# A change to a kernel

A Trainium2 kernel in raw Bass. Each change is traced through the code before it is run; then its result is given, and at the end why.

## The inputs

From the reference program:

~~~python
D_MODEL = 1024
BATCH = 1
SEQ = 512
DEPTH = 2
GRID_W = 64
CTX_LEN = 256
N_MIXERS = 2
N_GLA_LAYERS = (DEPTH + 1) // 2
N_MLA_LAYERS = DEPTH // 2
EPS = 1e-6
GLA_HEADS = 4
GLA_DK = D_MODEL // 2 // GLA_HEADS
GLA_DV = D_MODEL // GLA_HEADS
GLA_GATE_RANK = 16
GLA_GATE_NORMALIZER = 16.0
GLA_CHUNK = 64
GLA_IN = 2 * GLA_HEADS * GLA_DK + 2 * GLA_HEADS * GLA_DV
MLA_HEADS = 8
MLA_NOPE = 128
MLA_ROPE = 64
MLA_QK = MLA_NOPE + MLA_ROPE
MLA_V = 128
MLA_Q_RANK = 384
MLA_KV_RANK = 256
MLA_DOWN = MLA_Q_RANK + MLA_KV_RANK + MLA_ROPE
ROPE_THETA = 10000.0
ROPE_FREQS = MLA_ROPE // 4
Q_BLOCK = 128
D_FF = 2816
CONV_W = 3
HEAD_DIM = 64
SWA_Q_HEADS = 8
SWA_KV_HEADS = 2
WINDOW = 128
BLOCK = 128
DIFF_HEADS = 4
DIFF_QK_DIM = 64
DIFF_V_DIM = 2 * DIFF_QK_DIM
D_FF_2 = ((8 * D_MODEL // 3 + 127) // 128) * 128
CONV_WIDTH = 3
NEG = -1e30
SWA_Q = SWA_Q_HEADS * HEAD_DIM
SWA_KV = SWA_KV_HEADS * HEAD_DIM
DIFF_Q = DIFF_HEADS * 2 * DIFF_QK_DIM
DIFF_V = DIFF_HEADS * DIFF_V_DIM
def setup_inputs(seed=0):
    out = dict(first_inputs(seed))
    for name, value in second_inputs(seed + 1).items():
        if name != "x":
            out[name + "_2"] = value
    return out
def setup_inputs(seed=0):
    import zlib
    import numpy as np
    out = dict(_drawn_inputs(seed))
    spreads = {}
    factors = {'gla_gate_b': 4.126,
     'gla_out_norm': 4.358,
     'mla_q_lora_norm': 8.0,
     'mla_kv_lora_norm': 3.168,
     'mla_q_norm': 8.0,
     'mla_k_norm': 8.0,
     'ffn_conv_b': 3.029,
     'qn_a_2': 8.0,
     'kn_a_2': 8.0,
     'sink_2': 8.0,
     'qn_b_2': 5.516,
     'kn_b_2': 5.922,
     'lk2_2': 4.175,
     'subln_2': 3.916,
     'g_ffn_2': 3.25,
     'conv_b_2': 4.673}
    for name, (base, spread) in spreads.items():
        noise = np.random.default_rng([zlib.crc32(name.encode()), seed]).standard_normal(out[name].shape)
        drawn = base * np.exp(spread * noise) if base else spread * noise
        out[name] = __import__('jax').numpy.asarray(drawn.astype(out[name].dtype))
    for name, factor in factors.items():
        out[name] = (out[name] * factor).astype(out[name].dtype)
    return out
~~~

## The kernel

This version passes the check below. Parts that the changes do not touch are left out, as marked.

~~~python
from contextlib import ExitStack
import numpy as np
import concourse.bass as bass
from concourse import mybir
F32 = mybir.dt.float32
F32R = mybir.dt.float32r
I32 = mybir.dt.int32
ALU = mybir.AluOpType
ACT = mybir.ActivationFunctionType
AX = mybir.AxisListType
P = 128
D = 1024
DT = D // P
NX, NC_ = 512, 256
NT = NX + NC_
# ... lines 16 to 19 left out
FIRST_RAW = 3
# ... lines 21 to 41 left out
C_ID, C_ONE, C_BLK, C_LAM, C_SEL, C_FIX = 0, 128, 256, 384, 390, 392
# ... lines 43 to 84 left out
        self.sems, self.n, self.passed = sems, {k: 0 for k in sems}, []
    def at(self, name, lag=0, on=None):
        v = self.n[name] - lag
        return (self.sems[on or name], v) if v > 0 else None
    def next(self, name, by=1):
        self.n[name] += by
        return self.at(name)
    def out(self, name, by=1):
        self.n[name] += by
        self.passed = [*self.passed[-1:], self.at(name)]
        return self.sems[name], by
# ... lines 96 to 202 left out
def mla_specs(QN0, QR0, MK0, MV0):
    s = [dict(kind="norm", latent="q", k=3, dmas=2, segs=ONLY_X, half=True, dim=64, gain="qn_rope",
              dst=QR0 + j * NX, rope=QR0 + j * NX) for j in range(4)]
    s += [dict(kind="norm", latent="q", k=3, dmas=1, segs=ONLY_X, half=False, dim=P, gain="qn_nope",
               dst=QN0 + h * NX) for h in range(8)]
    s += [dict(kind="norm", latent="kv", k=2, dmas=1, segs=ALL, half=False, dim=P, gain="kn_nope",
               dst=MK0 + h * NT) for h in range(8)]
    return s
def second_specs(QA0, KA0, VA0, QB0, KB0, VB0):
    def normed(dst, gain, dmas=1):
        return dict(kind="norm", k=8, dmas=dmas, segs=ONLY_X, half=True, dim=64, gain=gain, dst=dst, rope=dst)
    def turned(dst, pitch):
        return dict(kind="turn", k=8, dmas=1, segs=ONLY_X, dst=dst, pitch=pitch)
    s = [normed(QA0 + j * NX, "qn_a", 2) for j in range(4)]
    s += [normed(KA0, "kn_a"), turned(VA0, P)]
    s += [normed(QB0 + m * NX, "qn_b") for m in range(4)]
    s += [normed(KB0 + m * NX, "kn_b") for m in range(4)]
    s += [turned(VB0 + m * P, NX) for m in range(4)]
    return s
def build(nc, A, out):
    ctx = ExitStack()
    with ctx:
        def sb(name, shape, dt=F32):
            return ctx.enter_context(nc.sbuf_tensor(name, shape, dt))
# ... lines 227 to 240 stand in the diff
        CS = sb("silu_c", [P, 2 * DT + 30])
        ADA_IN = sb("modulation_weights", [P, 1024])
        ST = sb("row_stats", [P, 64])
        DEC = sb("chunk_decay", [P, 2, 7 * NCH])
        LAM = sb("lambdas", [P, 8])
        G1S = sb("ones_gate", [P, DT])
        VT = sb("vectors", [P, N_VEC])
# ... lines 248 to 269 left out
        PS = ctx.enter_context(nc.psum_tensor("psum", [P, 8, 512], F32))
# ... lines 271 to 324 left out
        def in_two(at, pitch, first, then):
            return lambda j: at + j * pitch if j < first else then + (j - first) * pitch
# ... lines 327 to 360 left out
        def halves(ap):
            return ap.rearrange("p (a b) -> p a b", a=2)
        RS = X[:, 0:2, NX:NT]
        SCALED = [ADA_IN[:, 0:NX], ADA_IN[:, NX:2 * NX]]
        QA0, KA0, VA0, QB0, KB0, VB0, PT2, E2 = 8192, 10240, 10752, 11264, 13312, 15360, 17408, 19456
        names = """setup_dma x_in0 x_in1 x_in2 x_in3 x_in4 x_in5 x_in6 x_in7 pc_dma w_in0 w_in1 w_in2 w_in3 w_in4 w_in5 ada_in0 ada_in1 ada_in2 ada_in3 ada_in4 ada_in5 ada_in6 ada_in7 rows_in rows_silu block_in0 block_in1 block_in2 block_in3 late_in0 late_in1 out_dma w2_dma
            vt_in ready act_own dve_own w_hi w_lo lin_done free_a free_v
            tr_done cs_made ada_done ada_turned rows_made mod_made res_sq sq_added sum_done rs_made t_made h_hi h_done
# ... lines 369 to 375 stand in the diff
            if kind == 1:
                return v_("conv_w", l * 132 + tap * 44 + part * FT + half * FH + i)
            return v_("conv_w2", l * 66 + tap * FT + half * FH + i)
        def bias_col(kind, l, part, half, i):
# ... lines 380 to 413 left out
        def turned(h, v):
# ... lines 415 to 442 left out
        MLA_ROPES, ROPES, ROPE_LAG = 5, 13, 4
        MLA_TAILS = 20
        KPE_TURNED = f_(8448, NX)
        ROTATED = [ADA_IN[:, 0:NX], ADA_IN[:, NX:2 * NX]]
# ... lines 447 to 452 stand in the diff
        def one_over_sums(q):
            return f_(E2 + (1 + q // 2) * 1024 + 6 * P + q % 2 * P, P)
        def band_step(n):
            return 2 * (n - BAND) if BAND <= n < 18 else None
        def window(q):
            return max(0, q - 1), min(3, q + 1) - max(0, q - 1) + 1
        block = ctx.enter_context(nc.Block())
        const, weights = A["const"], A["weights"]
        NFIX = [C_FIX + i * PC for i in range(4)]
# ... lines 462 to 512 left out
        def _(pool):
            C = Counts(sems)
            pool.dma_start(CF[:, :], const[:, 0:C_FIX]).then_inc(*C.out("setup_dma", 16))
            def swap_rows(to, dst, landed):
                for row in range(2):
                    pool.dma_start(to[row:P:2, :], AF[1 - row:P:2, dst:dst + NX]).then_inc(*C.out(landed, 16))
            def swap(dst, made, turned):
                pool.wait_ge(sems["tail_made"], made)
# ... lines 521 to 526 stand in the diff
                    pool.wait_ge(sems["mod_made"], FIRST + b - 1)
                pool.dma_start(ada_block(b), A["ada"][b]).then_inc(*C.out(f"late_in{b % 2}", 16))
            pool.wait_ge(sems["kpe_made"], 1)
            swap_rows(KPE_TURNED, KPE0, "kpe_in")
            specs = mla_specs(QN0, QR0, MK0, MV0)
            for n in range(4):
                swap(specs[n]["rope"], n + 1, n)
            specs = second_specs(QA0, KA0, VA0, QB0, KB0, VB0)
# ... lines 535 to 547 stand in the diff
                for t in tiles:
                    if inside is None:
                        pe.wait_ge(sems["w_lo"], t + 1)
                    wait(pe, C.at(free, lag=slots - 1) if freed is None else freed or None)
                    C.n[free] += 1
                n_k = ROWS[tiles[0]]
                for k in range(n_k):
# ... lines 555 to 557 left out
                    for t in tiles:
                        if inside is not None and k == 0:
                            pe.wait_ge(sems["w_lo"], t + 1)
                        for a, (w, x) in enumerate(((w_hi(t), hi), (w_hi(t), lo), (w_lo(t), hi))):
                            for s, m in pieces(segs):
                                last = mm(lin_at(t, segs, slots, upper)[:, s:s + m], w[:, c], x(k, s, m),
# ... lines 564 to 574 left out
            def norm_sum(segs, at=None):
                dst = at if at is not None else ffn_sum(C.n["lin_done"]) if segs is ALL else PS[:, 4, :]
                pe.wait_ge(*C.next("sq_added", 6))
                for s, n in pieces(segs):
                    mm(dst[:, s:s + n], ones, SQSUM[:, s:s + n], start=True, stop=False)
                pe.wait_ge(*C.next("res_sq", 8))
                for s, n in pieces(segs):
                    last = mm(dst[:, s:s + n], ones, T[:, 5, s:s + n], start=False, stop=True)
# ... lines 583 to 585 left out
            def modulation(k):
# ... lines 587 to 589 left out
                for a in range(DT):
                    j = a % 4
                    last = mm(PS[32 * j:32 * j + 32, 6 + k % 2, 0:256], CS[:, 2 * a:2 * a + 32], ada_weights(k)[:, a * 256:(a + 1) * 256],
                              start=(a < 4), stop=(a >= 4))
                last.then_inc(*C.out("ada_done"))
            def turn_modulation(k):
                pe.wait_ge(sems["rows_made"], k + 1)
                for v in range(2):
                    last = mm(PS[:, 6 + k % 2, 256 + 2 * v:258 + 2 * v], mod_rows(k)[:, v * P:(v + 1) * P], CF[:, C_SEL:C_SEL + 2],
# ... lines 599 to 601 left out
            def first_sum():
                for k in (0, 1, 2, 3, 7):
# ... lines 604 to 607 left out
                    for s, n in pieces(ALL):
                        last = mm(pair(0)[:, s:s + n], ones, FIRST_SQ[k][:, s:s + n], start=(k == 0), stop=(k == 7))
# ... lines 610 to 620 left out
            linear(3, ALL, hi, lo, "free_a", 4, progress("h_done", 8), inside=ahead_of)
            def values_tile(u, c):
                t = C.n["lin_done"]
                pe.wait_ge(sems["w_lo"], t + 1)
                for r in range(NTT):
                    if c == 0:
                        if u == 0 and r == 4:
                            pe.wait_ge(*C.at("free_a", lag=1))
                        if u == 1 and r == 0:
                            pe.wait_ge(*C.at("free_a"))
# ... lines 631 to 633 left out
                    for k in range(2):
                        w = slice(k * NX, (k + 1) * NX)
                        h, l = hi(2 * c + k)[:, rows], lo(2 * c + k)[:, rows]
                        mm(gla_value_bank(u, r), h, w_hi(t)[:, w], start=(c == 0 and k == 0), stop=False)
                        mm(gla_value_bank(u, r), l, w_hi(t)[:, w], start=False, stop=False)
                        last = mm(gla_value_bank(u, r), h, w_lo(t)[:, w], start=False, stop=(c == 3 and k == 1))
# ... lines 640 to 667 left out
            pe.wait_ge(*C.at("free_a"))
# ... lines 669 to 688 left out
                def at(d, t):
                    return PS[:, d, t * P:(t + 1) * P] if t < 4 else PS[:, 2, d * 256 + (t - 4) * P:d * 256 + (t - 3) * P]
# ... lines 691 to 707 left out
            for h in range(GH):
                first = C.n["upd"]
# ... lines 710 to 715 left out
                def carried(j):
                    for d in range(2):
                        t = GLA_ORDER[d][j]
                        pe.wait_ge(sems["upd"], first + 2 * (j - 1) + d + 1)
# ... lines 720 to 781 left out
            class Tail:
                def __init__(self):
                    self.n = 0
                def stage2(self, spec, behind):
                    par = self.n % 2
                    self.n += 1
                    pe.wait_ge(*C.at("free_a", lag=behind))
# ... lines 789 to 830 left out
            specs = mla_specs(QN0, QR0, MK0, MV0)
# ... lines 832 to 845 left out
            def value_row(i):
# ... lines 847 to 849 left out
                if i < 4:
                    pe.wait_ge(*C.at("free_a", lag=int(i < 2)))
# ... lines 852 to 854 left out
                for k in range(2):
                    w = slice(k * NX, (k + 1) * NX)
                    rows_hi, rows_lo = r_(a + k * NT, P), r_(a + 1536 + k * NT, P)
                    mm(value_bank(i), rows_hi, w_hi(t)[:, w], start=(k == 0), stop=False)
                    mm(value_bank(i), rows_lo, w_hi(t)[:, w], start=False, stop=False)
                    last = mm(value_bank(i), rows_hi, w_lo(t)[:, w], start=False, stop=(k == 1))
# ... lines 861 to 864 left out
            pipeline(specs, lin, first_values)
            VM = AF[:, MV0:MV0 + 6 * D].rearrange("p (t v) -> p t v", v=D)
            first = C.n["nm_made"]
            def block_of(n):
                return 2 * (n // 8) + n % 2, n // 2 % 4
            def plain(n):
                h, q = block_of(n)
                if n >= 2:
                    pe.wait_ge(sems["e_made"], n - 1)
                for a, m in ((0, NX), (NX, NC_)):
                    mm(flat(2 + n % 2)[:, a:a + m], f_(QN0 + h * NX + q * P, P), f_(MK0 + h * NT + a, m), start=True, stop=False)
            def rotated(p):
                for a, m in ((0, NX), (NX, NC_)):
                    for n in (2 * p, 2 * p + 1):
                        h, q = block_of(n)
                        rows = slice(64 * (n % 2), 64 * (n % 2) + 64)
                        last = mm(flat(2 + n % 2)[:, a:a + m], AF[rows, QR0 + h // 2 * NX + q * P:QR0 + h // 2 * NX + (q + 1) * P],
                                  AF[rows, KPE0 + a:KPE0 + a + m], start=False, stop=True)
                last.then_inc(*C.out("sc_done"))
            def turn(n):
                pe.wait_ge(sems["p_made"], n + 1)
                if n:
                    pe.wait_ge(sems["pt_made"], n)
                for t in range(6):
                    last = pe.transpose(flat(0)[:, t * P:(t + 1) * P], E1[n % 4][:, t * P:(t + 1) * P], ident)
                last.then_inc(*C.out("tp_done"))
            def values(n):
                h, q = block_of(n)
                pe.wait_ge(sems["pt_made"], n + 1)
                if q == 0 and h >= 2:
                    pe.wait_ge(sems["y_done"], h - 1)
                for t in range(6):
                    last = mm(PS[:, 2 + h % 2, q * P:(q + 1) * P], VM[:, t, h * P:(h + 1) * P], PT1[n % 4][:, t * P:(t + 1) * P],
                              start=(t == 0), stop=(t == 5))
                if q == 3:
                    last.then_inc(*C.out("pv_done"))
# ... lines 901 to 922 left out
            for name in ("nm_made", "e_made", "p_made", "pt_made"):
                C.n[name] += 32
            residual(ONLY_X, hi_of(NX), lo_of(NX), progress("y_done", 8), 2, 4)
            ffn(ONLY_X)
            specs = second_specs(QA0, KA0, VA0, QB0, KB0, VB0)
# ... lines 928 to 930 left out
            for l in range(2):
                def sums():
                    norm_sum(ONLY_X)
                    pe.wait_ge(*C.next("lam_in"))
                    mm(PS[:, 5, 0:2], ones, ST[:, 32:34], start=True, stop=True).then_inc(*C.out("lam_sum"))
                first, t0 = C.n["free_a"], C.n["lin_done"]
                tails, turns, normed = C.n["tail_sum"], MLA_ROPES + ROPES * l, MLA_NORMS + 13 * l
                base, fed = C.n["nm_made"], C.n["y_done"]
                def taken_from(n):
                    if specs[n]["kind"] == "norm":
                        pe.wait_ge(sems["tail_rs"], normed + sum(s["kind"] == "norm" for s in specs[:n + 1]))
# ... lines 942 to 953 stand in the diff
                def scores(n):
                    if n >= 16:
                        return
                    j, q = n // 4, n % 4
# ... lines 958 to 961 left out
                    else:
                        pe.wait_ge(sems["nm_made"], base + n)
                    for hf in range(2):
                        last = mm(PS[:, 4 + hf, 0:n_k * P],
# ... lines 966 to 968 left out
                def turn(n):
# ... lines 970 to 973 left out
                    pe.wait_ge(sems["e_made" if n < SCALED_AFTER else "p_made"], base + n + 1)
                    if n:
                        pe.wait_ge(sems["pt_made"], base + n)
                    if 2 <= n <= SCALED_AFTER + 1:
                        pe.wait_ge(sems["factor_made"], SCALED_AFTER * l + n - 1)
                    for hf in range(2):
                        for t in range(n_k):
                            a = E2 + q * 1024 + hf * n_k * P + t * P
                            last = pe.transpose(PS[:, 6 + hf, t * P:(t + 1) * P], f_(a, P), ident)
                    if 1 <= n <= SCALED_AFTER:
                        pe.wait_ge(sems["p_made"], base + n)
                        last = pe.transpose(PS[:, 6, 3 * P:4 * P], one_over_sums((n - 1) % 4), ident)
                    last.then_inc(*C.out("tp_done"))
                def values(n):
# ... lines 988 to 991 left out
                    pe.wait_ge(sems["pt_made"], base + n + 1)
                    if q == 0 and j:
                        pe.wait_ge(sems["y_scaled"], 3 * l + j)
                    for t in range(n_k):
                        for hf in range(2):
                            a = PT2 + (q % 2) * 1024 + hf * n_k * P + t * P
                            last = mm(PS[64 * hf:64 * hf + 64, 2, q * P:(q + 1) * P],
                                      f_(VA0 + (lo_k + t) * P + 64 * hf, 64), f_(a, P), start=(t == 0), stop=(t == n_k - 1))
                    last.then_inc(*C.out("pv_done"))
                wide = base + 16
                def wide_scores(n):
# ... lines 1003 to 1005 left out
                    if n == 0:
                        pe.wait_ge(sems["nm_made"], wide)
                    elif n == 1:
                        pe.wait_ge(sems["pt_made"], wide)
                    else:
                        pe.wait_ge(sems["e_made"], wide + n - 1)
                    for c in range(2):
                        last = mm(PS[:, 4 + 2 * (n % 2) + c, :],
# ... lines 1014 to 1016 left out
                def between(n):
                    p = band_step(n)
                    def at(k):
                        if n == 0 and k == 3:
                            sums()
                        if p is not None:
                            if k == 0:
                                scores(p)
                            if k == 2:
                                turn(p - 1)
                            if k == 4:
                                values(p - 2)
# ... lines 1029 to 1035 stand in the diff
                        if p is not None:
                            if k == 6:
                                turn(p)
                            if k == 7:
                                values(p - 1)
                    return at
                ready = progress("raw_done", 8)
                for n in range(18):
                    linear(1, ONLY_X, raw_hi, raw_lo, "free_a", 2, ready if n == 0 else None, between(n), t0)
                for name in ("nm_made", "e_made", "p_made", "pt_made"):
                    C.n[name] += 16
                base = C.n["nm_made"]
                def turn(n):
                    pe.wait_ge(sems["p_made"], base + n + 1)
                    if n:
                        pe.wait_ge(sems["pt_made"], base + n)
                    else:
                        taken_from(17)
                    for t in range(4):
                        last = pe.transpose(PS[:, 0, t * P:(t + 1) * P], f_(E2 + n % 4 * 1024 + t * P, P), ident)
                    last.then_inc(*C.out("tp_done"))
                def values(n):
                    j, q = n // 4, n % 4
                    pe.wait_ge(sems["pt_made"], base + n + 1)
                    if j and (j < 3 or q == 0):
                        pe.wait_ge(*C.at("sub_rs"))
                    elif j == 0:
                        pe.wait_ge(sems["y_done"], fed + 4)
                    rows = slice(q * P, (q + 1) * P) if j == 3 else slice(0, NX)
                    for t in range(4):
                        last = mm(PS[:, 2, rows], VB[:, t, j * P:(j + 1) * P], PTB[:, t, rows], start=(t == 0), stop=(t == 3))
                    if q == 3:
                        last.then_inc(*C.out("pv_done"))
                def square_sum(j):
                    pe.wait_ge(*C.next("od_made"))
                    C.n["sub_rs"] += 1
                    mm(PS[:, 0 if j == 3 else 2, :], ones, T[:, 1, 0:NX], start=True, stop=True).then_inc(*C.out("sum_done"))
# ... lines 1073 to 1088 left out
                ready = progress("y_done", 4)
# ... lines 1090 to 1092 left out
                after = C.n["lin_done"]
                def last_block(k, t):
                    if k == 0 and t == after:
                        values(15)
                    if k == 0 and t == after + 2:
                        square_sum(3)
                for name in ("nm_made", "e_made", "p_made", "pt_made"):
                    C.n[name] += 16
                residual(ONLY_X, lambda k, a, n: hi2(k + 4, a, n), lambda k, a, n: lo2(k + 4, a, n), progress("y_done", 4), 3, 4, inside=last_block)
                ffn(ONLY_X, True)
        @block.scalar
        def _(act):
            C = Counts(sems)
            eps = CF[:, C_LAM + 5:C_LAM + 6]
            def step(out_, in_, func, signal, after=None, **kw):
                wait(act, after or C.before_last())
                act.activation(out_, in_, func, **kw).then_inc(*C.out(signal))
            def load_set(which):
                act.add_instruction(mybir.InstLoadActFuncSet(name=nc.get_next_instruction_name(), act_func_set_id=which))
            def inverse_root(dst, src, dim, signal):
                step(dst, src, ACT.Ln, "act_own", scale=1.0 / dim, bias=eps)
                step(dst, dst, ACT.Exp, signal, after=C.at("act_own"), scale=-0.5)
            def split_to(last):
                while C.n["w_hi"] <= min(last, N_TILES - 1):
                    t = C.n["w_hi"]
                    act.wait_ge(sems[f"w_in{t % N_IN}"], 16 * (t // N_IN + 1))
                    step(w_hi(t), raw(t), ACT.Copy, "w_hi")
            def ahead():
                t = C.n["lin_done"]
                C.n["lin_done"] += 1
                split_to(t + 2)
                if C.n["w_hi"] == t + 3 and t + 3 < N_TILES and FREED[t + 3] < t:
                    split_to(t + 3)
                return t
            def norm(segs, shift, dim=D, splits=((2, 2),)):
# ... lines 1128 to 1142 left out
            def up_norm(segs, shift):
# ... lines 1144 to 1148 left out
                for k in range(DT):
                    act.wait_ge(*C.next("t_made"))
                    for s in segs:
                        to = wide_of(0)(k, s[0], seg_n(s)) if segs is ALL else hi_of(NX)(k, s[0], seg_n(s))
                        step(to, T[:, (0, 1, 3)[k % 3], s[0]:s[1]], ACT.Identity,
                             "h_hi" if s is segs[-1] else "act_own", bias=shift(k, s))
                    if k in (2, 5, 7):
                        split_to(t + {2: 3, 5: 4, 7: 5}[k])
            def factor():
                load_set(LN_EXP_SET)
                act.wait_ge(*C.next("sum_done"))
                inverse_root(RS, halves(PS[:, 4, :]), D, "rs_made")
            def raw_high(m, segs, rows):
                for s in segs:
                    step(rows["part"](m, 0, s), X[:, m, s[0]:s[1]], ACT.Identity,
                         "act_own" if rows["shift"] or s is not segs[-1] else "raw_hi", scale=rows["gain"](m, s), bias=v_("zero"))
                if rows["shift"]:
                    step(rows["shift"](m, 0), rows["mod"](m), ACT.Copy, "raw_hi")
            def residual(segs, squares, rows=None):
                nt, added = width(segs), C.n["sq_added"]
                for m in range(8):
# ... lines 1170 to 1172 left out
                    else:
                        ahead()
# ... lines 1175 to 1191 left out
            def ffn_up(kind, l, half, segs):
                nt = width(segs)
                for i in range(FH):
                    raw = kind == 2
                    for part in range(2):
                        t = ahead()
# ... lines 1198 to 1201 left out
                        if kind == 1 or part == 0:
# ... lines 1203 to 1205 left out
                            elif half == 0 and 2 * i + part < FIRST_RAW:
# ... lines 1207 to 1210 left out
                                for s in segs:
                                    of = raw_shift(2 * i + part)
                                    step(src[:, s[0]:s[1]], src[:, s[0]:s[1]], ACT.Identity, "act_own",
# ... lines 1214 to 1216 left out
                            step(T[:, part, 0:nt], src, ACT.Identity, "u_made",
                                 after=C.at("act_own") if half == 0 and 2 * i + part < FIRST_RAW and kind == 1 else None,
# ... lines 1219 to 1225 left out
                    step(r_(act_row(i, nt), nt), T[:, 3, 0:nt], ACT.Copy, "act_hi")
# ... lines 1227 to 1244 left out
            def mod_shift(l, kind):
                base = l * 96 + (0 if kind == 0 else 24) * 2
                return lambda k, s: MOD[:, base + 2 * k + (0 if s is SEG_X else 1):base + 2 * k + (0 if s is SEG_X else 1) + 1]
            split_to(0)
# ... lines 1249 to 1254 stand in the diff
                for d in range(2):
                    step(to[d], work(d), ACT.Abs, "act_own")
                for d in range(2):
                    step(to[d], to[d], ACT.Exp, "act_own", scale=-1.0)
# ... lines 1259 to 1275 left out
            for m in range(25):
                t = ahead()
                if 9 <= m <= 16:
                    for r in range(NTT if m in (12, 16) else 0):
                        act.wait_ge(*(C.next("tr_done") if r < NTT - 1 else C.at("lin_done")))
                        step(f_(V0 + r * D + (m - 9) // 4 * NX, NX), gla_value_bank((m - 9) // 4, r), ACT.Copy, "vt_done")
# ... lines 1282 to 1286 left out
                if m == 0:
                    step(f_(Z1_0, NT), src, ACT.Identity, "free_a", bias=v_("gate_one"))
                elif m <= 8:
                    step(f_(QK0 + (m - 1) * NT, NT), src, ACT.Copy, "free_a")
                else:
                    step(f_(R0 + (m - 17) * NT, NT), src, ACT.Silu, "free_a")
# ... lines 1293 to 1309 left out
            def keys_turned(h):
                act.wait_ge(*C.next("kt_done"))
                for d in range(2):
                    step(gla_tile(h, 4 + d), work(d), ACT.Copy, "kt_made")
            def high(h):
                for v in range(2):
                    act.wait_ge(*C.next("gated"))
                    step(r_(y_tile(h, v), NT), GATED[v], ACT.Copy, "h_hi")
            def taken(h):
                act.wait_ge(*C.next("o_done"))
                for n in range(2):
                    step(T[:, 4 + n, :], PSF[:, n * NT:(n + 1) * NT], ACT.Copy, "o_taken")
            def squared_out():
                for t in range(NTT):
                    scrap = (SQSUM, T[:, 3])[t % 2][:, 512:768]
                    step(scrap, normed_piece(t), ACT.Square, "sq_made", after=C.at("o_taken") if t == 0 else None,
                         accum_out=ST[:, t:t + 1])
            def normed():
                step(ST[:, 8:8 + NTT], ST[:, 0:NTT], ACT.Ln, "act_own", after=C.at("sq_made"), scale=1.0 / 256, bias=eps)
                step(ST[:, 8:8 + NTT], ST[:, 8:8 + NTT], ACT.Exp, "act_own", after=C.at("act_own"), scale=-0.5)
                for t in range(NTT):
                    step(normed_piece(t), normed_piece(t), ACT.Identity, "on_made", after=C.at("act_own") if t == 0 else None,
# ... lines 1332 to 1370 left out
            def pipeline(specs, slots, latents):
                for n in range(len(specs) + 1):
# ... lines 1373 to 1385 left out
                    if n >= 1:
                        par, sp_ = (n - 1) % 2, specs[n - 1]
                        C.n["tail_sum"] += 1
                        if sp_["kind"] == "norm":
# ... lines 1390 to 1396 left out
            def squares(m):
                n_t, nt, base, _, _ = LATENTS[m]
                wait(act, C.at("free_a"))
# ... lines 1400 to 1404 left out
            def latent_high(m):
                n_t, nt, _, _, dst = LATENTS[m]
                for t in range(n_t):
                    act.wait_ge(*C.next("t_made"))
                    if m:
                        step(thirds(r_(dst + t * nt, nt)), KV_BUFS[t], ACT.Copy, "h_hi")
                    else:
                        step(r_(dst + t * nt, nt), T[:, 3 if t % 2 == 0 else 5, 0:nt], ACT.Copy, "h_hi")
            def latents(n):
# ... lines 1414 to 1419 left out
                if n == 20:
                    ahead()
                    value_row(0)
            def value_row(i):
                act.wait_ge(*value_ready(i))
                step(value_rows(i), value_bank(i), ACT.Copy, "v_even")
            for m in range(6):
                ahead()
                act.wait_ge(*C.next("down_taken"))
                segs = ONLY_X if m < 3 else ALL
                for s in segs:
                    part = down_latent(m)[:, s[0]:s[1]]
                    step(part, part, ACT.Identity, "free_a" if s is segs[-1] else "act_own",
# ... lines 1433 to 1443 left out
            def exps(n):
                b = n % 2
                act.wait_ge(*C.next("nm_made"))
                step(E1[n % 4], flat(2 + b), ACT.Exp, "e_made", scale=SC,
                     bias=ST[:, 16 * b + 1:16 * b + 2], accum_out=ST[:, 16 * b + 2:16 * b + 3])
            def turned(n):
                act.wait_ge(*C.next("tp_done"))
                step(PT1[n % 4], flat(0), ACT.Copy, "pt_made")
            def outputs(h):
                act.wait_ge(*C.next("pv_done"))
                step(r_(h * NX, NX), PS[:, 2 + h % 2, :], ACT.Copy, "y_hi")
            value_row(2)
            value_row(4)
            ahead()
# ... lines 1458 to 1462 left out
            for p in range(18):
                for s in (2 * p, 2 * p + 1):
                    if 2 <= s < 32:
                        exps(s)
                    if 2 <= s < 34:
                        turned(s - 2)
# ... lines 1469 to 1472 left out
            specs = second_specs(QA0, KA0, VA0, QB0, KB0, VB0)
            SC = 0.125
            for l in range(2):
# ... lines 1476 to 1478 left out
                ahead()
                tails, summed = C.n["tail_made"], C.n["tail_sum"]
                def squared(n):
                    act.wait_ge(*C.next("raw_scaled"))
# ... lines 1483 to 1488 stand in the diff
                    act.wait_ge(sems["tail_sum"], summed + n + 1)
                    if n >= 2:
                        act.wait_ge(sems["tail_made"], tails + n - 1)
                    inverse_root(T[:, 4 + n % 2, 0:NX], PS[:, 0, :], 64, "tail_rs")
                def exps(n):
# ... lines 1494 to 1496 left out
                    act.wait_ge(*C.next("nm_made"))
                    for hf in range(2):
                        e = f_(E2 + q * 1024 + hf * w, w)
                        step(e, e, ACT.Exp, "act_own", scale=-1.0, bias=ST[:, 16 * q + 4 + hf:16 * q + 5 + hf],
                             accum_out=ST[:, 16 * q + 8 + hf:16 * q + 9 + hf])
                    step(ST[:, 16 * q + 10:16 * q + 12], ST[:, 16 * q + 6:16 * q + 8], ACT.Exp, "e_made")
                def turned(n):
# ... lines 1504 to 1506 left out
                    act.wait_ge(*C.next("tp_done"))
                    step(f_(PT2 + n % 2 * 1024, 2 * w).rearrange("p (h k) -> p h k", h=2), PS[:, 6:8, 0:w], ACT.Copy, "pt_made")
                C.n["pv_done"] += SCALED_AFTER
                def factor_copied(n):
# ... lines 1511 to 1513 left out
                    if q == 0 and j >= 2:
                        act.wait_ge(sems["y_scaled"], 3 * l + j - 1)
                    step(FACTOR[j % 2][:, q * P:(q + 1) * P], PS[:, 6, 3 * P:4 * P], ACT.Copy, "factor_made")
                def outputs(j):
                    if j < 3:
                        act.wait_ge(*C.next("y_scaled"))
                        step(halves(r_(j * NX, NX)), NORMED, ACT.Copy, "y_hi")
                    else:
                        act.wait_ge(*C.next("pv_done", 4))
                        step(r_(j * NX, NX), PS[:, 2, :], ACT.Copy, "y_hi")
                def wide_exps(n):
                    q = n % 4
                    act.wait_ge(*C.next("nm_made"))
                    for c in range(2):
                        step(f_(E2 + q * 1024 + c * NX, NX), PS[:, 4 + 2 * (n % 2) + c, :], ACT.Exp,
                             "e_made" if c else "act_own", scale=SC, bias=ST[:, 16 * q + 4 + c:16 * q + 5 + c],
                             accum_out=ST[:, 16 * q + 8 + c:16 * q + 9 + c])
# ... lines 1531 to 1539 stand in the diff
                        factor_copied(p - 2)
                        tail_root(n - 1)
                    if p is not None:
                        turned(p)
                        exps(p + 1)
# ... lines 1545 to 1553 left out
                def turned(n):
                    act.wait_ge(*C.next("tp_done"))
                    step(PTB[:, :, n % 4 * P:(n % 4 + 1) * P], PS[:, 0, :].rearrange("p (t q) -> p t q", q=P),
                         ACT.Copy, "pt_made")
                def taken(j):
                    act.wait_ge(*C.next("pv_done"))
                    if j == 3:
                        step(T[:, 1, 0:NX], PS[:, 2, :], ACT.Square, "od_made")
                    step(T[:, 0, 0:NX], PS[:, 2, :], ACT.Copy, "act_own")
                    if j < 3:
                        step(T[:, 1, 0:NX], PS[:, 2, :], ACT.Square, "od_made")
# ... lines 1565 to 1567 left out
                def outputs(j):
                    act.wait_ge(*C.next("t_made"))
                    step(r_(j * NX + 4 * NX, NX), T[:, 3, 0:NX], ACT.Copy, "y_hi")
                for n in range(16):
                    if n % 2 == 0:
                        ahead()
                        C.n["free_v"] += 1
                    turned(n)
# ... lines 1576 to 1589 left out
        def _(dve):
            C = Counts(sems)
            def step(op, signal, *args, after=None, **kw):
                wait(dve, after or C.before_last())
                op(*args, **kw).then_inc(*C.out(signal))
            tt, stt, ts, cp = dve.tensor_tensor, dve.scalar_tensor_tensor, dve.tensor_scalar, dve.tensor_copy
            def split_to(last):
                while C.n["w_lo"] <= min(last, N_TILES - 1):
                    t = C.n["w_lo"]
                    dve.wait_ge(sems["w_hi"], t + 1)
                    step(tt, "w_lo", w_lo(t), raw(t), w_hi(t).bitcast(F32), ALU.subtract)
            def ahead():
                t = C.n["lin_done"]
                C.n["lin_done"] += 1
                split_to(t + 2)
                return t
            def up_norm(segs, gain, shift):
# ... lines 1607 to 1614 left out
                def taken(j):
# ... lines 1616 to 1618 left out
                    step(tt, "up_taken", halves(raw_taken_to(segs, j)), halves(src[:, 0:nt]), halves(T[:, 2, 0:nt]), ALU.mult)
                scaled(0)
                for k in range(DT):
# ... lines 1622 to 1624 left out
                    for s in segs:
                        hi, lo = [wide_of(n)(k, s[0], seg_n(s)) if segs is ALL else (hi_of, lo_of)[n](NX)(k, s[0], seg_n(s)) for n in range(2)]
                        step(stt, "h_done" if s is segs[-1] else "dve_own", lo,
                             T[:, (0, 1, 3)[k % 3], s[0]:s[1]], shift(k, s), hi.bitcast(F32), ALU.add, ALU.subtract)
# ... lines 1629 to 1855 left out
            def masked(h, fill):
# ... lines 1857 to 1873 left out
                halves = [T[:, d, :].rearrange("p (a n) -> p a n", a=2) for d in range(2)]
# ... lines 1875 to 2046 left out
            def probs(n):
                b = n % 2
                dve.wait_ge(*C.next("e_made"))
                step(dve.reciprocal, "dve_own", ST[:, 16 * b + 3:16 * b + 4], ST[:, 16 * b + 2:16 * b + 3])
                step(ts, "p_made", E1[n % 4], E1[n % 4], ST[:, 16 * b + 3:16 * b + 4], None, ALU.mult, after=C.at("dve_own"))
            def low(h):
                dve.wait_ge(*C.next("y_hi"))
# ... lines 2054 to 2079 left out
            specs = second_specs(QA0, KA0, VA0, QB0, KB0, VB0)
# ... lines 2081 to 2084 left out
            for l in range(2):
# ... lines 2086 to 2107 left out
                def probs(n):
                    e, s, w, _ = stats(n)
                    dve.wait_ge(*C.next("e_made"))
# ... lines 2111 to 2116 left out
                    step(tt, "p_made", e, e, ST[:, s + 12:s + 14].rearrange("p (h o) -> p h o", o=1).broadcast_to([P, 2, w]), ALU.mult,
                         after=C.at("dve_own"))
                def values_scaled(j):
                    dve.wait_ge(*C.next("factor_made", 4))
                    dve.wait_ge(*C.next("pv_done", 4))
                    step(tt, "y_scaled", NORMED, halves(PS[:, 2, :]), halves(FACTOR[j % 2]), ALU.mult)
                def low(j):
                    dve.wait_ge(*C.next("y_hi"))
# ... lines 2125 to 2127 left out
                def scaled(n):
                    dve.wait_ge(sems["lin_done"], t0 + n + 1)
                    step(tt, "raw_scaled", halves(T[:, 2 + n % 2, 0:NX]), halves(lin_at(t0 + n, ONLY_X, 2, t0)), RS, ALU.mult,
                         after=C.at("tail_made") if n >= 2 else None)
# ... lines 2132 to 2146 left out
                def wide_probs(n):
                    s = 16 * (n % 4)
                    e = [f_(E2 + n % 4 * 1024 + c * NX, NX) for c in range(2)]
                    dve.wait_ge(*C.next("e_made"))
# ... lines 2151 to 2192 left out
                def low(j):
                    dve.wait_ge(*C.next("y_hi"))
# ... lines 2195 to 2233 left out
~~~

## The check

Each version is built for the chip and then run in the instruction-level simulator with its race detector on. The run must end, and the outputs must be finite and agree with the reference within bounds. A version can fail by a data race, a semaphore race, a deadlock, NaN or inf, wrong values, a read of memory that it has not written, or a refusal by the build. The simulator fills memory that was never written with NaN and refuses most reads of bytes that still belong to an earlier tile.

## Change 1, to the kernel above

~~~diff
--- before.py
+++ after.py
@@ -227,14 +227,16 @@
         as_loaded = ExitStack()
         AF = as_loaded.enter_context(nc.sbuf_tensor("arena", [P, ARENA], F32))
         RAW = as_loaded.enter_context(nc.sbuf_tensor("w_raw", [P, RING], F32))
+        T = as_loaded.enter_context(nc.sbuf_tensor("temps", [P, 6, NT], F32))
+        CF = as_loaded.enter_context(nc.sbuf_tensor("fixed_constants", [P, C_FIX], F32))
         as_loaded.close()
         AR = sb("arena_r", [P, ARENA], F32R)
         WL = sb("w_lo", [P, RING], F32R)
+        TR = sb("temps_r", [P, 6, NT], F32R)
+        CR = sb("fixed_r", [P, C_FIX], F32R)
         WH = sb("w_hi", [P, RING], F32R)
         X = sb("X", [P, DT, NT])
-        T = sb("temps", [P, 6, NT])
         SQSUM = sb("square_sum", [P, NT])
-        CF = sb("fixed_constants", [P, C_FIX])
         CP = sb("phase_constants", [P, PC])
         MOD = sb("modulation", [P, 2 * 48 * 2])
         GAIN = sb("norm_gains", [P, 64])
@@ -369,7 +371,7 @@
             vt_done z_shared z_done z_taken l_made b_made exps_made ends_made ks_made lk_made qk_made q2_made kt_done kt_made sc_done mt_made
             state_done upd o_done o_taken sq_made on_made ot_done ot_taken gated u_made silu_made prod_made act_hi act_ready
             tail_sum tail_rs tail_made rot_in0 rot_in1 kpe_in rope_made down_taken key_taken v_done v_even v_odd up_taken lat_sq lat_sum kpe_squared cn_done kpe_made
-            nm_made e_made p_made tp_done pt_made pv_done factor_made y_scaled y_hi y_done od_made
+            tail_hi tail_lo nm_made e_made p_made tp_done pt_made pv_done factor_made y_scaled y_hi y_done od_made
             lam_in lam_sum lam_exp sub_rs zero_made raw_hi raw_done raw_scaled dve_gate""".split()
         sems = {n: ctx.enter_context(nc.semaphore(n)) for n in names}
         def conv_col(kind, l, tap, part, half, i):
@@ -447,6 +449,10 @@
         PT1 = [AF[:, PT0 + i * NT:PT0 + (i + 1) * NT] for i in range(4)]
         PTB = AF[:, PT2:PT2 + 2048].rearrange("p (t q) -> p t q", q=NX)
         BAND = 9
+        def square_high(n):
+            return TR[:, 2 * (n % 2):2 * (n % 2) + 2, NX:NT]
+        def square_low(n):
+            return TR[:, n % 2, 0:NX]
         SCALED_AFTER = 12
         NORMED = X[:, 2:4, NX:NT]
         FACTOR = [f_(E2 + q * 1024 + NX, NX) for q in (0, 3)]
@@ -521,6 +527,10 @@
                 if turned >= 2:
                     pool.wait_ge(sems["rope_made"], turned)
                 swap_rows(ROTATED[turned % 2], dst, f"rot_in{turned % 2}")
+            def low_square(n):
+                pool.wait_ge(*C.next("tail_hi"))
+                pool.tensor_tensor(halves(square_low(n)), halves(T[:, n % 2, 0:NX]), square_high(n).bitcast(F32),
+                                   ALU.subtract).then_inc(*C.out("tail_lo"))
             pool.wait_ge(sems["lin_done"], FFN_T[0] + 2)
             for b in range(MIX_BLOCKS, MIX_BLOCKS + FFN_BLOCKS):
                 if b >= MIX_BLOCKS + 2:
@@ -535,13 +545,16 @@
             for l in range(2):
                 turned = 4 + ROPES * l
                 for n in range(18):
-                    if specs[n].get("rope") is not None:
-                        swap(specs[n]["rope"], MLA_TAILS + 18 * l + n + 1, turned)
+                    if specs[n]["kind"] == "norm":
+                        low_square(n)
+                    if n and specs[n - 1].get("rope") is not None:
+                        swap(specs[n - 1]["rope"], MLA_TAILS + 18 * l + n, turned)
                         turned += 1
         @block.tensor
         def _(pe):
             C = Counts(sems)
-            ident, ones, blk = CF[:, C_ID:C_ID + P], CF[:, C_ONE:C_ONE + P], CF[:, C_BLK:C_BLK + P]
+            ident, ones, blk = CF[:, C_ID:C_ID + P], CF[:, C_ONE:C_ONE + P], CR[:, C_BLK:C_BLK + P].bitcast(F32)
+            blk_r = CR[:, C_BLK:C_BLK + P]
             mm = pe.matmul
             def linear(n, segs, hi, lo, free, slots, ready=None, between=None, upper=0, inside=None, freed=None):
                 tiles = range(C.n["lin_done"], C.n["lin_done"] + n)
@@ -942,12 +955,14 @@
                     else:
                         pe.wait_ge(sems["tail_made"], tails + n + 1)
                 def tail(n):
-                    pe.wait_ge(sems["free_a"], first + n + 1)
                     if n:
                         taken_from(n - 1)
                     if specs[n]["kind"] == "norm":
-                        last = mm(PS[:, 0, :], blk, T[:, n % 2, 0:NX], start=True, stop=True)
+                        pe.wait_ge(*C.next("tail_lo"))
+                        mm(halves(PS[:, 0, :]), blk_r, square_high(n), start=True, stop=False)
+                        last = mm(PS[:, 0, :], blk_r, square_low(n), start=False, stop=True)
                     else:
+                        pe.wait_ge(sems["free_a"], first + n + 1)
                         for t in range(4):
                             last = pe.transpose(PS[:, 0, t * P:(t + 1) * P], T[:, n % 2, t * P:(t + 1) * P], ident)
                     last.then_inc(*C.out("tail_sum"))
@@ -1029,7 +1044,7 @@
                                 scores(p + 1)
                         if n == 17 and k == 3:
                             wide_scores(0)
-                        if n and k == (3 if p is None else 5):
+                        if n and k == (6 if p is None else 5):
                             tail(n - 1)
                         if n == 17 and k == 6:
                             wide_scores(1)
@@ -1249,6 +1264,7 @@
             act.wait_ge(*C.next("setup_dma", 16))
             norm(ALL, mod_shift(0, 0), splits=((-1, 1), (0, 2), (5, 3)))
             load_set(SILU_SET)
+            step(CR[:, C_BLK:C_BLK + P], CF[:, C_BLK:C_BLK + P], ACT.Copy, "act_own")
             def softplus(h):
                 act.wait_ge(*C.next("z_done", 2))
                 to = [log_gate(h, d) for d in range(2)]
@@ -1483,6 +1499,8 @@
                     if n >= 2:
                         act.wait_ge(sems["tail_sum"], summed + n - 1)
                     step(T[:, n % 2, 0:NX], T[:, 2 + n % 2, 0:NX], ACT.Square if specs[n]["kind"] == "norm" else ACT.Copy, "free_a")
+                    if specs[n]["kind"] == "norm":
+                        step(square_high(n), halves(T[:, n % 2, 0:NX]), ACT.Copy, "tail_hi", after=C.at("free_a"))
                 def tail_root(n):
                     if specs[n]["kind"] != "norm":
                         return
@@ -1531,9 +1549,9 @@
                 for n in range(1, 18):
                     squared(n - 1)
                     p = band_step(n)
+                    ahead()
                     if p is None:
                         tail_root(n - 1)
-                    ahead()
                     if p is not None:
                         turned(p - 1)
                         exps(p)
~~~

### Trace

1. Hunks in order.
 - Allocation: T and CF move into `as_loaded`, closed before AR, WL, `TR`, `CR` are made; the plain `sb` T and CF go.
 - Names: semaphores `tail_hi`, `tail_lo`.
 - Helpers: `square_high(n)` is TR rows 2(n%2) and the next, columns 512:768; `square_low(n)` is TR row n%2, columns 0:512.
 - Pool: `low_square`; the second-block loop calls it before the swap of spec n-1.
 - PE: `blk` is read through CR; `blk_r` is F32R; `tail` does two F32R matmuls into bank 0 after `tail_lo`.
 - `between`: tail moves from k 3 to k 6 when `p is None`.
 - ACT: an in-place Copy of the blk columns; a copy to `square_high` in `squared`; `ahead()` before `tail_root`.

2. Do the aliases line up? Allocated first: AF, RAW, T, CF with sizes ARENA, RING, 6*NT, C_FIX. After the close: AR, WL, TR, CR with the same four sizes in the same order, all 4-byte. AF/AR and RAW/WL already depend on this reuse, so T/TR and CF/CR fall on the same offsets. The sum of bytes is unchanged, since the two tensors were already there.

3. Is blk safe to rewrite in place? The DMA brings CF columns 0:392; ACT passes `act.wait_ge(*C.next("setup_dma", 16))` before the Copy. The columns written are 256:384; ones is 128:256, eps is column 389, C_SEL is 390. So PE matmuls with ones and ACT bias reads touch other bytes. The printed reader of blk is the norm tail; MLA tails (lines 789 to 830 are left out) start after `pe.wait_ge(*C.at("free_a", lag=behind))`, a much later ACT signal. ACT is a strict FIFO on the Trainium skill's tensor-engine page, and the `before_last` waits chain completions besides. Copy is a filler in every activation set. Closed.

4. `squared(n)` by hand. n=0: Square writes T row 0 columns 0:512, free_a+1. Then `step(square_high(n), halves(...), ACT.Copy, "tail_hi", after=C.at("free_a"))` waits for that Square, and writes rows 0 and 1, columns 512:768. n=1: row 1, and rows 2 and 3 columns 512:768. n=2 reuses the n=0 bytes, after `act.wait_ge(sems["tail_sum"], summed + n - 1)`, i.e. one tail finished, tail 0, whose matmuls read both parts. n=13, the last norm, waits for 12 tails, so tail 11 is done. Spec 5 is a turn; squared(7) waits for 6 tails, which includes tail 5's transposes.

5. Does anything else live in columns 512:768 of rows 0 to 3 in this phase? Visible users there take `0:NX`: `scaled` T[:, 2+n%2, 0:NX], roots T[:, 4+n%2, 0:NX], the differential part T[:, 0/1/3, 0:NX], norm_sum row 5 over ONLY_X pieces. RS and NORMED are in X. Users of full NT rows (such as `o_taken`) belong to the first block, long since ordered. DVE lines 2132 to 2146 are left out; nothing printed clashes.

6. Pool subtract. `pool.wait_ge(*C.next("tail_hi"))` follows completion of the ACT copy, so both the Square and the copy's read of row n%2 are over. Output and first input are the same bytes and the same pattern, [128,2,256], elementwise and all SBUF; each core serves its own 16 partitions, so no Q7 core reads another's output. The result carries F32R and the input high part is bitcast to F32, the shape of the DVE `w_lo` split. The Trainium skill does not say that GpSimd may write F32R; no printed line refuses it.

7. PE tail. `pe.wait_ge(*C.next("tail_lo"))` counts one per norm; tails and `low_square` both run in spec order and skip 5 and 14 to 17. The removed `free_a` wait is covered: tail_lo follows tail_hi follows free_a; linear retains its own slot wait on free_a. Bank 0: `halves(PS[:, 0, :])` is [128,2,256], 512 fp32, one bank, start=True; the second matmul covers the same 512 columns with start=False and adds. Both operands are F32R. `taken_from(n - 1)` still precedes, so the previous root has read bank 0.

8. Values: high plus low, against a blk presumably of zeros and ones exact in F32R, restore the square nearly to fp32. F is not suggested.

9. Pool swap counts. Old: spec n waited `MLA_TAILS + 18*l + n + 1`. New at n for spec n-1: `MLA_TAILS + 18 * l + n`, the same number. Spec 17 has no rope, so nothing is dropped after n=17.

10. Can pool order now close a cycle? Pool does low(i-2), swap(i-3), low(i-1). swap(i-3) waits for tail_made(i-3) and for the rope two earlier: turned starts at 4 while rope_made includes the extra kpe rope, so `rope_made >= turned` means rope(i-5). tail(i-1) on PE, hence tail_made(i-1), needs low(i-1), hence rope(i-5). Could DVE reach rope(i-5) only after tail(i-1)? The DVE loop is left out, but ROPE_LAG is 4, and BAND = 9 gives a check: scores(0) at n=9, k=0 needs the spec 4 keys, so rope(4) must come before scaled(9), which waits for lin 9. That puts rope(m) in the iteration of scaled(m+4) at the latest, so rope(i-5) falls in iteration i-1, and tail(i-1), which needs scaled(i-1), squared and the PE tail inside lin i, comes in iteration i. No cycle follows from these lines. The spec 5 gap loosens it: swap(6) needs only rope 3.

11. Start of the loop: low(0) needs squared(0), then low(1) needs squared(1), which needs raw_scaled(1) and lin 1. lin 1 contains tail(0) at k 6, which needs low(0), already first on Pool. Swap(0) follows low(1); nothing in lin 1 needs it with a lag of 4.

12. ACT order for n in 1..8: squared(n-1), `ahead()`, tail_root(n-1). ahead may wait for a weight DMA that itself waits for earlier tiles' lin_done, at worst lin n. Does lin n need tail_root(n-1)? PE tail(n-1) needs `taken_from(n - 2)`, root n-2, issued one iteration earlier, so no. For n of 9 and above ahead already preceded.

13. The inserted ACT step shifts `before_last`. After sq, hi, the next step waits for sq; inverse_root uses the same explicit `after` form, and cross-engine consumers wait for tail_hi or later named signals. Second pass l=1: squared(0) rewrites rows last read by tail 12 of l=0, whose tail_sum ACT waited for in tail_root(12).

14. Weighing: no fault emerges from printed lines. The riskiest access is the Pool rewrite of T row n%2 in place, closed by the tail_hi wait before it and `tail_sum >= summed + n - 1` ahead of the next Square. Residual risk is a cycle through unseen DVE lines, or the F32R output on Pool. The forecast is that the version will pass.

Verdict before the run: it passes the check (chance of passing: 77 in 100).

### Result

The version passed the check. It also gave the right result on a Trainium2 chip.

## Why change 1 passed

A near version read memory that it had not written, or went out of bounds:

~~~text
RuntimeError: Attempt to read data for sbuf tensor fixed_r (id: 13) accessed memory that's potentially conflicting with
  - fixed_constants (line 231, 
~~~

From that version to this one:

~~~diff
--- before.py
+++ after.py
@@ -554,5 +554,5 @@
         def _(pe):
             C = Counts(sems)
-            ident, ones, blk = CF[:, C_ID:C_ID + P], CF[:, C_ONE:C_ONE + P], CF[:, C_BLK:C_BLK + P]
+            ident, ones, blk = CF[:, C_ID:C_ID + P], CF[:, C_ONE:C_ONE + P], CR[:, C_BLK:C_BLK + P].bitcast(F32)
             blk_r = CR[:, C_BLK:C_BLK + P]
             mm = pe.matmul
@@ -1265,4 +1265,5 @@
             norm(ALL, mod_shift(0, 0), splits=((-1, 1), (0, 2), (5, 3)))
             load_set(SILU_SET)
+            step(CR[:, C_BLK:C_BLK + P], CF[:, C_BLK:C_BLK + P], ACT.Copy, "act_own")
             def softplus(h):
                 act.wait_ge(*C.next("z_done", 2))
~~~

The place most easily broken is `blk_r = CR[:, C_BLK:C_BLK + P]`, the stationary operand of the two new matmuls. The DMA fills those bytes under the name `CF`; `CR` is another tensor on the same offsets, made after `as_loaded.close()`.

The deciding rule is the checker's, stated with the check and borne out by the message: most reads are refused while the bytes still belong to an earlier tile. Columns 256 to 383 must therefore be written as `CR` before PE reads them as `CR`. `step(CR[:, C_BLK:C_BLK + P], CF[:, C_BLK:C_BLK + P], ACT.Copy, "act_own")` does so, after `setup_dma`.

The near version has `blk_r` but not this Copy. Its message names a read of `fixed_r` whose memory conflicts with `fixed_constants`. The message as printed does not show the reading instruction, but `blk_r` is the only use of `CR` in that version, and only the two matmuls of `tail` read it.

The other differing line keeps the other direction right. After the Copy the bytes belong to `fixed_r`, so `blk` becomes `CR[:, C_BLK:C_BLK + P].bitcast(F32)`. The Copy without that line is not run. `ident` and `ones` stay in `CF` on columns the Copy does not write.

In `T` and `TR`, `square_high` and `square_low` are each written as `TR` before PE reads them.

The trace in hindsight. The forecast was right. Step 3 came nearest: it found the Copy ordered after `setup_dma` and off other columns. It asked only whether the rewrite is safe, not that the read of `blk_r` needs it, and step 2 checked offsets, not which name owns the bytes; so the reason is partial.

Step 13 is false in "rows last read by tail 12 of l=0": row 0 is read again by the transposes of tails 14 and 16, and `taken` writes it later. Tail 12 is the last tail reader only of the `square_high` columns. Step 13 is also too wide in "inverse_root uses the same explicit `after` form": only its Exp has `after`, while its Ln takes `before_last`.

The run settles the doubts of steps 6 and 14: F32R output on Pool is accepted, and no cycle arose. Steps 5 and 10 leaned on left-out DVE lines; step 10 extended one case, rope(4), to every rope.

To carry over. When a tensor gets a second name of another dtype over the same bytes, check for each read that the last write to those bytes was made under the name being read, and that older readers move to the new name once it is written, unless the bytes are first written again under the old one.
